# A change to a kernel

A Trainium2 kernel in Tile. Each change is traced through the code before it is run; then its result is given, and at the end why.

## The inputs

From the reference program:

~~~python
D_MODEL = 1024
BATCH = 1
SEQ = 256
DEPTH = 1
DEC_BATCH = 1
DEC_SEQ = 2048
PAST_LEN = 512
GRID_W = 64
N_HEADS = 4
HEAD_DIM = 64
V_DIM = 2 * HEAD_DIM
ATTN_WIDTH = N_HEADS * V_DIM
QK_WIDTH = N_HEADS * 2 * HEAD_DIM
N_FOUR_GROUPS = 4
FOUR_GROUP = 128
FOUR_WIDTH = N_FOUR_GROUPS * FOUR_GROUP
PROJ_WIDTH = 2 * QK_WIDTH + ATTN_WIDTH + FOUR_WIDTH
MIX_WIDTH = ATTN_WIDTH + FOUR_WIDTH
D_FF = 4 * D_MODEL
ROPE_BASE = 10000.0
ROPE_AXIS_DIM = HEAD_DIM // 2
Q_BLOCK = 128
EPS = 1e-6
kernel_name = "hybrid_diffattn_fnet_prefix_dit_step"
_drawn_inputs = setup_inputs
def setup_inputs(seed: int = 0) -> dict:
    key = jax.random.key(seed)
    ks = jax.random.split(key, 24)
    f32 = jnp.float32
    nrm = lambda k, shape, s: (jax.random.normal(k, shape, f32) * s)
    return {
        'x_prompt': nrm(ks[0], (BATCH, SEQ, D_MODEL), 1.0),
        'x_sample': nrm(ks[1], (DEC_BATCH, DEC_SEQ, D_MODEL), 1.0),
        'c': nrm(ks[2], (DEC_BATCH, D_MODEL), 1.0),
        'cache_k': nrm(ks[3], (DEC_BATCH, DEPTH, PAST_LEN, N_HEADS, 2, HEAD_DIM), 1.0),
        'cache_v': nrm(ks[4], (DEC_BATCH, DEPTH, PAST_LEN, N_HEADS, V_DIM), 1.0),
        'c_ctx': nrm(ks[5], (D_MODEL,), 1.0),
        'w_mod': nrm(ks[6], (DEPTH, D_MODEL, 6 * D_MODEL), 0.5 * D_MODEL ** -0.5),
        'b_mod': nrm(ks[7], (DEPTH, 6 * D_MODEL), 0.02),
        'norm1_g': 1.0 + nrm(ks[8], (DEPTH, D_MODEL), 0.02),
        'w_in': nrm(ks[9], (DEPTH, D_MODEL, PROJ_WIDTH), D_MODEL ** -0.5),
        'q_norm_g': 1.0 + nrm(ks[10], (DEPTH, HEAD_DIM), 0.02),
        'k_norm_g': 1.0 + nrm(ks[11], (DEPTH, HEAD_DIM), 0.02),
        'lambda_q1': nrm(ks[12], (DEPTH, HEAD_DIM), 0.1),
        'lambda_k1': nrm(ks[13], (DEPTH, HEAD_DIM), 0.1),
        'lambda_q2': nrm(ks[14], (DEPTH, HEAD_DIM), 0.1),
        'lambda_k2': nrm(ks[15], (DEPTH, HEAD_DIM), 0.1),
        'subln_g': 1.0 + nrm(ks[16], (DEPTH, V_DIM), 0.02),
        'w_four': nrm(ks[17], (DEPTH, N_FOUR_GROUPS, FOUR_GROUP, FOUR_GROUP), FOUR_GROUP ** -0.5),
        'w_out': nrm(ks[18], (DEPTH, MIX_WIDTH, D_MODEL), MIX_WIDTH ** -0.5),
        'norm2_g': 1.0 + nrm(ks[19], (DEPTH, D_MODEL), 0.02),
        'w1': nrm(ks[20], (DEPTH, D_MODEL, D_FF), D_MODEL ** -0.5),
        'w2': nrm(ks[21], (DEPTH, D_FF, D_MODEL), D_FF ** -0.5),
    }
def setup_inputs(seed=0):
    import zlib
    import numpy as np
    out = dict(_drawn_inputs(seed))
    spreads = {}
    factors = {'cache_k': 4.783,
     'cache_v': 4.024,
     'norm1_g': 3.117,
     'q_norm_g': 8.0,
     'k_norm_g': 2.759,
     'lambda_q1': 8.0,
     'lambda_k1': 3.667,
     'lambda_q2': 64.0,
     'lambda_k2': 8.0,
     'subln_g': 23.943,
     'norm2_g': 6.17}
    for name, (base, spread) in spreads.items():
        noise = np.random.default_rng([zlib.crc32(name.encode()), seed]).standard_normal(out[name].shape)
        drawn = base * np.exp(spread * noise) if base else spread * noise
        out[name] = __import__('jax').numpy.asarray(drawn.astype(out[name].dtype))
    for name, factor in factors.items():
        out[name] = (out[name] * factor).astype(out[name].dtype)
    return out
~~~

## The kernel

This version passes the check below. Parts that the changes do not touch are left out, as marked.

~~~python
import math
from contextlib import ExitStack
import numpy as np
import concourse.bass as bass
import concourse.tile as tile
from concourse import mybir
from concourse.masks import make_identity
F32 = mybir.dt.float32
F32R = mybir.dt.float32r
AF = mybir.ActivationFunctionType
ALU = mybir.AluOpType
AX = mybir.AxisListType
PSUM = bass.MemoryType.PSUM
DRAM = bass.MemoryType.DRAM
P = 128
D = 1024
KD = D // P
# ... lines 18 to 22 left out
DFF = 4096
# ... lines 24 to 26 left out
TSTEP, AVS = 5.2, 6
FULL = (4, 14)
PSCALE = 512 / math.sqrt(256 * 128)
def f32(ap):
    return ap.bitcast(F32)
def body(tc, a, out):
    nc = tc.nc
    ctx = ExitStack()
    with ctx:
# ... lines 36 to 55 left out
        ident = cst("ident", [P, P])
# ... lines 57 to 61 left out
        modc = cst("modc", [P, 48, 2])
        scale1 = cst("scale1", [P, KD, 2])
        scale2 = cst("scale2", [P, KD, 2])
# ... lines 65 to 146 left out
        def mk_gate(pps, dst, c0, s, halves=(0, 1)):
            for hf in halves:
                pg = pps.tile([P, 512], F32, tag="pg", name=f"pg{c0}_{s}_{hf}", bufs=1)
                for j in range(4):
                    col = modc[:, c0 + hf * 4 + j, s:s + 1]
                    nc.tensor.matmul(pg[:, j * P:(j + 1) * P], col.to_broadcast([P, P]), ident, start=True, stop=True)
                nc.scalar.copy(dst[:, hf * 512:hf * 512 + 512], pg)
        def norm(pool, xt, nm, dst=None):
            junk = pool.tile([P, D], mybir.dt.bfloat16, tag="nsq", name=f"nsq{nm}", bufs=1)
# ... lines 156 to 158 left out
            rs = pool.tile([P, 1], F32, tag="nrs", name=f"nrs{nm}")
            pow_mhalf(rs, ss, 1)
            nc.vector.tensor_scalar_mul(xt if dst is None else dst, xt, rs)
        def mod_T(pool, pps, xn, scale, shift0, s, nm, bufs=1):
            hT = pool.tile([P, KD, P], F32, tag="hT", name=f"hT{nm}", bufs=bufs)
            for b in range(2):
                pt = pps.tile([P, 4, P], F32, tag="pt", name=f"pt{nm}_{b}")
# ... lines 166 to 168 left out
                for j in range(4):
                    k = b * 4 + j
                    nc.scalar.activation(hT[:, k, :], pt[:, j, :], AF.Identity,
                                         bias=modc[:, shift0 + k, s:s + 1], scale=scale[:, k, s:s + 1])
            return hT
        right = ExitStack()
        with ExitStack() as c1:
            p1 = c1.enter_context(tc.tile_pool(name="p1", bufs=2))
            wp = c1.enter_context(tc.tile_pool(name="p1w", bufs=1))
            pp = c1.enter_context(tc.tile_pool(name="p1p", bufs=2, space=PSUM))
            pps = c1.enter_context(tc.tile_pool(name="p0p", bufs=1, space=PSUM))
# ... lines 180 to 182 left out
            def t2r(nm):
                return po.tile([P, 512], F32R, tag="t2r", name=nm, bufs=6)
            X, HH, PJ, RS, QK = {}, {}, {}, {}, {}
# ... lines 186 to 203 left out
            def squares(i, m, single=False):
                if m == 0:
                    RS[i] = (p1.tile([P, 16], F32, tag="qss", name=f"qss{i}"), p1.tile([P, 16], F32, tag="qrs", name=f"qrs{i}"))
                ss, rs = RS[i]
                sq = t2(f"sq{i}_{m}")
                nc.scalar.activation(sq, PJ[i, m], AF.Square)
                nc.vector.tensor_reduce(ss[:, m * 8:m * 8 + 8], sq.rearrange("p (g d) -> p g d", d=64), axis=AX.X, op=ALU.add)
                c = slice(m * 8, m * 8 + 8) if single else slice(0, 16)
                if m == 1 or single:
                    nc.vector.tensor_scalar(ss[:, c], ss[:, c], 1.0 / 64, EPS, op0=ALU.mult, op1=ALU.add)
                    nc.gpsimd.tensor_tensor(rs[:, c], ss[:, c], mhalf[:, c], op=ALU.pow)
# ... lines 215 to 219 left out
            def qk_post(i, ms=(0, 1), dst=None):
# ... lines 221 to 224 left out
                rs = RS[i][1]
# ... lines 226 to 254 left out
            def head_T(src, nm):
                pt = pp.tile([P, 4, P], F32, tag="pt", name=f"pt{nm}")
# ... lines 257 to 259 left out
                ptf = pt.rearrange("p h t -> p (h t)")
# ... lines 261 to 344 left out
            with tc.manual_schedule():
                with tc.tile_pool(name="p0r", bufs=3) as rows, tc.tile_pool(name="p0m", bufs=KD - 3, side="right") as more:
# ... lines 347 to 356 left out
                    pt0 = [pp.tile([P, 4, P], F32, tag="pt", name=f"pta0_{b}") for b in range(2)]
# ... lines 358 to 375 left out
                with tc.tile_pool(name="p0h", bufs=6, reuse_waits="tile") as halves:
# ... lines 377 to 414 left out
                    pt1 = [pp.tile([P, 4, P], F32, tag="pt", name=f"pta1_{b}") for b in range(2)]
# ... lines 416 to 438 left out
                po = c1.enter_context(tc.tile_pool(name="p1o", bufs=2, reuse_waits="tile"))
# ... lines 440 to 449 left out
            wm, LAST = None, N1 - 1
# ... lines 451 to 557 left out
        with ExitStack() as c2:
            yp = c2.enter_context(tc.tile_pool(name="f_y", bufs=1, side="right", reuse_waits="tile"))
            ft = c2.enter_context(tc.tile_pool(name="f_t", bufs=2, reuse_waits="tile"))
            fw = c2.enter_context(tc.tile_pool(name="f_w", bufs=1, reuse_waits="tile"))
            pp = c2.enter_context(tc.tile_pool(name="f_p", bufs=2, space=PSUM, reuse_waits="tile"))
# ... lines 563 to 573 left out
            def pab(nm):
                return pp.tile([P, 512], F32, tag="ab", name=f"pab{nm}", bufs=5)
# ... lines 576 to 617 left out
            def even_odd(n, t):
                d, T = DD[n], n // P // 2
# ... lines 620 to 633 left out
            def prep(n):
                for _ in range(min(n, len(PREP))):
                    fn, *args = PREP.pop(0)
                    fn(*args)
            def head_T2(m, pt):
                for h in range(H):
                    nc.tensor.transpose(pt[:, h * P:h * P + P], qko[m][:, h * P:h * P + P], ident)
                return [f32(x).rearrange("p (h t) -> p h t", h=H) for x in split(pt, f"qkT{LAST}_{m}")]
            with tc.manual_schedule():
                ptq = [pp.tile([P, 512], F32, tag="y", name=f"pt{LAST}_{m}", bufs=3) for m in range(2)]
# ... lines 644 to 646 left out
                jm, k0, kn = (fw.tile([P, P], F32, tag=x, name=x) for x in ("jm", "k0", "kn"))
                for t in (jm, k0, kn):
                    nc.gpsimd.memset(t, 0.0)
                nc.gpsimd.tensor_copy(jm[:, 1:P], ident[:, P - 1:0:-1])
                nc.gpsimd.tensor_copy(k0[:, 0:1], ident[:, 0:1])
                nc.gpsimd.tensor_scalar(kn[:, 0:1], ident[:, 0:1], -1.0, 0.0, op0=ALU.mult, op1=ALU.add)
# ... lines 653 to 667 left out
                A = [None] * 4
# ... lines 669 to 682 left out
                for nm in ("c256", "s256", "c1024", "s1024", "c512", "s512"):
                    MT[nm] = [dft(m, nm, t) for t, m in enumerate(mats[nm])]
# ... lines 685 to 690 left out
                for g in range(4):
                    B = ab(g, 1, [O[t] for t in range(4)], so, 512, "o")
# ... lines 693 to 702 left out
                for n, (ea, ma, eb, mb), w, p in (
# ... lines 704 to 707 left out
                    for g in range(4):
# ... lines 709 to 714 left out
                        if n == "e" and g == 0:
                            q_store(LAST, parts[1])
# ... lines 717 to 722 left out
        with ExitStack() as c3_:
            aks = [kv_even.enter_context(tc.tile_pool(name="a_ke", bufs=1, side="right", reuse_waits="tile")),
                   c3_.enter_context(tc.tile_pool(name="a_ko", bufs=1, side="right", reuse_waits="tile"))]
# ... lines 726 to 728 left out
            pS = c3_.enter_context(tc.tile_pool(name="a_ps", bufs=1, space=PSUM, reuse_waits="tile"))
# ... lines 730 to 756 left out
            class Group:
                def __init__(self, hd, g):
                    self.hd, self.g, self.nm = hd, g, f"{hd.nm}_{g}"
                    self.S, self.mx, self.sm, self.p0, self.p1, self.tot = {}, {}, {}, {}, {}, {}
                    self.pt, self.A = {}, {}
                    self.po = None
# ... lines 763 to 770 left out
                def bank(self, nm, tag):
                    if self.edge is not None:
                        self.edge += 1
                        tag = "pt" if self.edge % 7 > 4 else "S"
# ... lines 775 to 777 left out
                def fill(self, j, m, b):
# ... lines 779 to 784 left out
                    S = self.bank(f"S{self.nm}_{j}_{m}_{b}", "S")
# ... lines 786 to 793 left out
                def exp(self, j, m, b):
# ... lines 795 to 807 left out
                    nc.scalar.activation(dst, S, AF.Exp, bias=self.mx[j][:, m, 6:7], accum_out=self.sm[j][:, m, b:b + 1])
# ... lines 809 to 830 left out
                def tr(self, kb):
                    if not kb:
                        self.edge = -1 if self.last else None
                    pt = self.bank(f"pt{self.nm}_{kb}", "pt")
                    for t in range(2):
                        for j in range(2):
                            c = (t * 2 + j) * P
                            nc.tensor.transpose(pt[:, c:c + P], self.p0[j][:, (kb + t) * P:(kb + t + 1) * P], ident)
                    self.pt[kb] = pt
                def ah(self, kb):
                    full = kb in self.hd.vf
                    t = at.tile([P, 512], F32 if full else F32R, tag="af" if full else "ah", name=f"ah{self.nm}_{kb}", bufs=2 if full else 4)
                    nc.scalar.copy(t, self.pt[kb])
                    self.A[kb] = [t]
                def al(self, kb):
                    t = at.tile([P, 512], F32R, tag="al", name=f"al{self.nm}_{kb}", bufs=4)
                    nc.vector.tensor_sub(t, self.pt[kb], f32(self.A[kb][0]))
                    self.A[kb].append(t)
                def mul(self, kb):
                    if self.po is None:
                        self.po = pS.tile([P, 512], F32, tag="po", name=f"po{self.nm}")
                    A = self.A.pop(kb)
                    for t in range(2):
# ... lines 854 to 857 left out
                        if len(A) == 1:
                            nc.tensor.matmul(self.po[:, 0:256], self.hd.vf[kb][:, t, :], A[0][:, c], start=first, stop=last)
                        else:
                            mm3(self.po[:, 0:256], self.hd.V[:, kb + t, 0, :], self.hd.V[:, kb + t, 1, :], A[0][:, c], A[1][:, c], first, last)
                def o1(self):
                    self.oT = at.tile([P, 256], F32, tag="oT", name=f"oT{self.nm}")
                    nc.scalar.copy(self.oT, self.po[:, 0:256])
                def o2(self):
                    for j in range(2):
                        nc.tensor.transpose(self.po[:, 256 + j * P:256 + j * P + P], self.oT[:, j * P:j * P + P], ident)
                def o3(self):
                    self.o = at.tile([P, 256], F32, tag="o", name=f"o{self.nm}")
                    nc.vector.tensor_copy(self.o, self.po[:, 256:512])
                def o4(self):
                    osq = at.tile([P, P], F32, tag="osq", name=f"osq{self.nm}", bufs=1)
                    self.oss = at.tile([P, 4], F32, tag="oss", name=f"oss{self.nm}")
                    for j in range(2):
                        nc.scalar.activation(osq, self.o[:, j * P:j * P + P], AF.Square, accum_out=self.oss[:, j:j + 1])
# ... lines 876 to 883 left out
            class Prompt(Group):
# ... lines 885 to 887 left out
                def scores(self, j):
                    self.S[j] = self.bank(f"S{self.nm}_{j}", "pt")
# ... lines 890 to 896 left out
                def exp(self, j):
# ... lines 898 to 900 left out
                    for m, d in enumerate((self.p0[j], self.p1[j])):
                        nc.scalar.activation(d, S[:, m * 256:m * 256 + 256], AF.Exp, bias=self.tl[j][:, m:m + 1],
                                             accum_out=self.tl[j][:, 2 + m:3 + m])
# ... lines 904 to 910 left out
                def ah(self):
                    t = at.tile([P, 512], F32R, tag="ahp", name=f"ah{self.nm}", bufs=1)
                    nc.scalar.copy(t, self.pt[0])
                    self.A[0] = [t]
                def al(self):
                    t = at.tile([P, 512], F32R, tag="alp", name=f"al{self.nm}", bufs=1)
                    nc.vector.tensor_sub(t, self.pt[0], f32(self.A[0][0]))
                    self.A[0].append(t)
                def mul(self):
                    self.po = self.bank(f"po{self.nm}", "pt")
                    super().mul(0)
                def o2(self):
                    self.po = self.bank(f"oo{self.nm}", "pt")
                    super().o2()
            ev = []
            def add(t, fn, *args):
                ev.append((t, len(ev), fn, args))
            T = TSTEP
            u = T / 5.0
            def load_wout():
# ... lines 931 to 934 left out
                for n, k in ((0, 0), (0, 1), (1, 2), (1, 3), (2, 4), (2, 5), (2, 6), (2, 7)):
                    w = f32(ts[n])[:, k % 2 * D:k % 2 * D + D] if n < 2 else f32(ts[n])[:, (k - 4) * D:(k - 3) * D]
                    nc.sync.dma_start(w, wv[:, k, :])
                    WOUT.append(w)
            for h in range(H):
                hd, hp = Head(0, h), Head(1, h)
                base = h * 32 * T
                add(base - 18 * T + 0.7 if h else -3.04 * T, hd.load_k)
                add(base - 14 * T + 0.7 if h else 0.9 * T, hd.load_v)
                add(base - 13 * T + 0.7 if h else 0.91 * T, hp.load_k)
                add(base - 13 * T + 0.71 if h else 0.92 * T, hp.load_v)
                gp, r = Prompt(hp, 0), base + 10 * T
                add(r - 2 * T, gp.qload)
                for j in range(2):
                    for t, fn in ((5.25, gp.scores), (5.85, gp.rowmax), (6.33, gp.exp), (8.0, gp.combine)):
                        add(r + t * u, fn, j)
                    r += 2 * T
                for t, fn, *args in ((5.25, gp.tr, 0), (6.33, gp.ah), (6.95, gp.al), (15.25, gp.mul), (16.33, gp.o1),
                                     (25.25, gp.o2), (25.9, gp.o3), (27.32, gp.o4), (28.557, gp.o5), (29.0, gp.o6)):
                    add(r + t * u, fn, *args)
                for g in range(hd.ng):
                    gr = Group(hd, g)
                    add(base - 2 * T + 0.6 * u if base else -3.03 * T, gr.qload)
                    for st in range(4):
                        j, m = divmod(st, 2)
                        t0 = base + st * T
                        for b in range(hd.nbk):
                            add(t0 - T + (0.76 + 0.66 * b) * u, gr.fill, j, m, b)
                            add(t0 - T + (1.26 + 0.66 * b) * u, gr.rowmax, j, m, b)
# ... lines 964 to 968 left out
                    for q in range(4):
                        w = base + (AVS + q) * T
# ... lines 971 to 976 left out
                        for n, kb in enumerate(order):
# ... lines 978 to 981 left out
                            add(w + T + (3.9 + 0.01 * n) * u, gr.mul, kb)
                    w = base + (AVS + 5) * T + 1.0 * u
                    for t, fn in ((0, gr.o1), (0.4, gr.o2), (0.75, gr.o3), (2.32, gr.o4), (3.557, gr.o5), (4.0, gr.o6)):
                        add(w + t * u, fn)
                    base += 4 * T
            add(base - 16 * T, load_wout)
            with tc.manual_schedule():
                for _, _, fn, args in sorted(ev, key=lambda e: (e[0], e[1])):
                    fn(*args)
        ORDER = (1, 6, 2, 7, 5, 4, 3)
        NF = DFF // P // 2
        w1s = a["w1"][0].rearrange("(k p) f -> p k f", p=P)
        RAW, HR = {}, {}
        def bf(q):
            b, f = divmod(q, NF)
            return b, (NF - 1 - f if b % 2 else f)
        def raw(nm, src):
            t = ms1.tile([P, 512], F32, tag="raw", name=nm, bufs=8)
            nc.sync.dma_start(t.rearrange("p (k f) -> p k f", f=src.shape[-1]) if len(src.shape) == 3 else t, src)
            return t
        def w_load(q):
            RAW[q] = {}
            for n in range(2):
                c0 = n * (DFF // 2) + bf(q)[1] * P
                for m in range(2):
                    nm = f"a{n + 1}{m + 1}"
                    RAW[q][nm] = raw(f"{nm}_{q}", w1s[:, 4 * m:4 * m + 4, c0:c0 + P])
        def hr_load(nm, src):
            t = ms1.tile([P, 4, 384], F32, tag="hr", name=nm, bufs=3)
            nc.sync.dma_start(t, src)
            return t
        def h_load(b, p):
            HR[b, p] = hr_load(f"hr{b}_{p}", hop[p][b])
# ... lines 1015 to 1018 left out
        def op(nm, shared=True):
# ... lines 1020 to 1029 left out
        def t_prep(n):
# ... lines 1031 to 1033 left out
            hi, lo = op(f"T{n}", n % (16 + AHEAD) < OPB)
            nc.scalar.copy(hi, src)
            nc.vector.tensor_sub(lo, src, f32(hi))
            TO[n] = hi, lo
        def s_load(m):
            i, r = divmod(m, 12)
            b, c = divmod(r, 4)
            SR[m] = hr_load(f"sr{m}", sop[PO[i]][b][:, 4 * c:4 * c + 4, :])
        def s_prep(m):
            src = SR[m // 2][:, m % 2 * 2:m % 2 * 2 + 2, :]
            pool, bufs = (ms2s, 2) if m % 3 < 2 else (own["t6"], 1)
            hi, lo = (pool.tile([P, 2, 384], F32R, tag=f"s{x}", name=f"s{x}{m}", bufs=bufs) for x in "hl")
            nc.scalar.copy(hi, src)
            nc.vector.tensor_sub(lo, src, f32(hi))
            SO[m] = hi, lo
        LEAD = 4
        NQ = 3 * NF
        TSETS = [b * NF + q for b, q0, w in ((0, 3, 5), (1, 1, 6), (2, 1, 5)) for q in range(q0, q0 + 2 * w, 2)]
        ITEMS = []
        for q in range(NQ):
            ITEMS += [(q, 1), (q, 6)] + ([(q - 1, 3)] if q else []) + [(q, 2), (q, 7), (q, 5), (q, 4)]
        ITEMS.append((NQ - 1, 3))
        def wset(q):
            return q - 1 if q and q % NF == 0 else q
        WO5, HO, LO = {}, {}, []
        LEFT = {1: "a11", 2: "a12", 3: "s4", 4: "a22", 5: "s1", 6: "s2", 7: "s3"}
        def w_cast(n):
            if n < len(ITEMS):
                q, p = wset(ITEMS[n][0]), ITEMS[n][1]
                if (q, p) not in WO5:
                    WO5[q, p] = op(f"W{q}_{p}")
                    nc.scalar.copy(WO5[q, p][0], RAW[q][LEFT[p]])
                    LO.append((q, p))
        def w_low():
            for q, p in LO:
                hi, lo = WO5[q, p]
                nc.vector.tensor_sub(lo, RAW[q][LEFT[p]], f32(hi))
            LO.clear()
# ... lines 1072 to 1077 left out
        def h_prep(b, p):
            src = HR.pop((b, p))
            pool = hpa if p in (1, 6) else hp
# ... lines 1081 to 1083 left out
                nc.scalar.copy(hi[:, c, :], t)
                nc.vector.tensor_sub(lo[:, c, :], t, f32(hi[:, c, :]))
            HO[b, p] = hi, lo
        def w_ahead():
            R = RAW[0]
            for n in (1, 2):
                R[f"s{n}"] = f32(ms2s.tile([P, 2, 384], F32R, tag="sl", name=f"wsa{n}", bufs=2)).rearrange("p a b -> p (a b)")[:, 0:512]
            nc.vector.tensor_add(R["s1"], R["a21"], R["a22"])
            nc.vector.tensor_sub(R["s2"], R["s1"], R["a11"])
            nc.vector.tensor_sub(R["a21"], R["a11"], R["a21"])
            R["s3"] = R["a21"]
        def mlp_ahead(part):
            if part == 0:
                for n in range(2):
# ... lines 1098 to 1110 stand in the diff
        fss = cst("fss", [P, 4])
        with ExitStack() as c4, ExitStack() as c4x, ExitStack() as c4w:
            t4 = c4.enter_context(tc.tile_pool(name="o_t", bufs=2, reuse_waits="tile"))
            wp = c4.enter_context(tc.tile_pool(name="o_w", bufs=1, reuse_waits="tile"))
            tx = c4x.enter_context(tc.tile_pool(name="o_x", bufs=2, reuse_waits="tile"))
            wp0 = c4w.enter_context(tc.tile_pool(name="o_w0", bufs=1, reuse_waits="tile"))
            pp = c4.enter_context(tc.tile_pool(name="o_p", bufs=2, space=PSUM, reuse_waits="tile"))
            g1 = [wp.tile([P, D], F32, tag=f"g1_{s}", name=f"g1_{s}") for s in range(2)]
            WO = [[[q.tile([P, 512], F32R, tag=f"wo{x}{hf}_{k}", name=f"wo{x}{hf}_{k}") for k in range(KD)] for x in "hl"]
                  for hf, q in ((0, wp0), (1, wp))]
            M, XT, XN, HT, PS = {}, {}, {}, {}, {}
            def w_split(hf):
                c = slice(hf * 512, hf * 512 + 512)
                wh, wl = WO[hf]
                for k in range(KD):
                    nc.scalar.copy(wh[k], WOUT[k][:, c])
                    nc.vector.tensor_sub(wl[k], WOUT[k][:, c], f32(wh[k]))
            def mix_load(i):
                src = a["x_prompt"][0][i * P:i * P + P] if i < 2 else a["x_sample"][0][i * P - NP:i * P - NP + P]
                if i == LAST:
                    XT[i] = [f32(ms2s.tile([P, 2, 384], F32R, tag="sh", name=f"xo{i}_{hf}", bufs=2)).rearrange("p a b -> p (a b)")[:, 0:512]
                             for hf in range(2)]
                    for hf in range(2):
                        nc.sync.dma_start(XT[i][hf], src[:, hf * 512:hf * 512 + 512])
                else:
                    XT[i] = tx.tile([P, D], F32, tag="x", name=f"xo{i}", bufs=3)
                    nc.sync.dma_start(XT[i], src)
                am = tx.tile([P, 512], F32, tag="am", name=f"am{i}")
                nc.sync.dma_start(am, att[i])
                mT = tx.tile([P, 8, P], F32, tag="mT", name=f"mT{i}")
                nc.sync.dma_start(mT[:, 4:8, :], four[:, i * P:i * P + P].rearrange("(k p) t -> p k t", p=P))
                M[i] = am, mT
            def mix(i):
                am, mT = M[i]
                pm = pp.tile([P, 4, P], F32, tag="pm", name=f"pmx{i}", bufs=1)
                for k in range(4):
                    nc.tensor.transpose(pm[:, k, :], am[:, k * P:k * P + P], ident)
                nc.scalar.activation(mT[:, 0:4, :], pm, AF.Copy, scale=cols[:, 96:97])
                mh = t4.tile([P, KD, P], F32R, tag="mh", name=f"mh{i}")
                ml = t4.tile([P, KD, P], F32R, tag="ml", name=f"ml{i}")
                nc.vector.tensor_copy(mh, mT)
                nc.vector.tensor_sub(ml, mT, f32(mh))
# ... lines 1153 to 1163 stand in the diff
                gt = t4.tile([P, 512], F32, tag="gt", name=f"gt{i}_{hf}")
                nc.vector.tensor_mul(gt, PS.pop((i, hf)), g1[s][:, hf * 512:hf * 512 + 512])
                nc.vector.tensor_add(x_half(i, hf), x_half(i, hf), gt)
            def x_store(i):
                if i == LAST:
                    for hf in range(2):
                        nc.sync.dma_start(xnew[i][:, hf * 512:hf * 512 + 512], XT[i][hf])
                else:
                    nc.sync.dma_start(xnew[i], XT[i])
            def x_norm(i):
                XN[i] = t4.tile([P, D], F32, tag="xn", name=f"xn{i}")
                norm(t4, XT[i], f"b{i}", XN[i])
            def finish(i):
                s = 1 if i < 2 else 0
                HT[i] = mod_T(t4, pp, XN.pop(i), scale2, 24, s, f"b{i}", bufs=4)
                t = i % NTH
                b, c = t // 3, slice(t % 3 * P, t % 3 * P + P)
                if i < NTH:
                    if t == NTH - 1:
                        for p, k in ((1, 0), (2, 4)):
                            nc.sync.dma_start(hop[p][b][:, :, c], HT[i][:, k:k + 4, :])
                    return
                ha, hb = HT.pop(t), HT.pop(i)
                b11, b21, b12, b22 = ha[:, 0:4, :], ha[:, 4:8, :], hb[:, 0:4, :], hb[:, 4:8, :]
                T = [t4.tile([P, 4, P], F32, tag="ht", name=f"ht{n}_{t}", bufs=6) for n in range(4)]
                nc.gpsimd.tensor_sub(T[0], b12, b11)
                nc.gpsimd.tensor_sub(T[1], b22, T[0])
                nc.gpsimd.tensor_sub(T[2], b22, b12)
                nc.gpsimd.tensor_sub(T[3], T[1], b21)
                for p, src in ((1, b11), (6, T[1]), (2, b21), (7, T[2]), (5, T[0]), (4, T[3]), (3, b22)):
# ... lines 1194 to 1222 stand in the diff
                        c4x.close()
# ... lines 1224 to 1248 stand in the diff
            pp = c5.enter_context(tc.tile_pool(name="m_p", bufs=2, space=PSUM, reuse_waits="tile"))
            PSB, U, G = {}, {}, {}
            def w_add(q, n):
                R = RAW[q]
                x, y, f = (("a21", "a22", nc.vector.tensor_add), ("s1", "a11", nc.vector.tensor_sub),
                           ("a11", "a21", nc.vector.tensor_sub), ("a12", "s2", nc.vector.tensor_sub))[n]
                t = t5.tile([P, 512], F32, tag=f"ws{n}", name=f"ws{n}_{q}", bufs=1)
                f(t, R[x], R[y])
                R[f"s{n + 1}"] = t
            TS = {}
            def ts_load(k):
                TS[k] = ms1.tile([P, 4, 384], F32, tag="hr", name=f"ts{k}", bufs=3).rearrange("p a b -> p (a b)").rearrange("p (n c) -> p n c", n=3)
                nc.sync.dma_start(TS[k][:, 0:2, :], w2s[:, 0, k, :].rearrange("p (n c) -> p n c", n=2))
                nc.sync.dma_start(TS[k][:, 2, :], w2s[:, 1, k, 512:1024])
# ... lines 1263 to 1267 left out
            def mms(q, p):
                b = q // NF
                bank = {1: "A", 2: "A", 6: "B", 7: "B", 5: "C", 3: "C", 4: "D"}[p]
                first = p in (1, 6, 5, 4)
                if first:
                    PSB[q, bank] = pp.tile([P, 384], F32, tag=f"p{bank}", name=f"p{bank}{q}")
                ps = PSB[q, bank]
                (wh, wl), (hh, hl) = WO5[wset(q), p], HO[b, p]
# ... lines 1276 to 1282 left out
            def squares():
                for q, nm, z in SQ:
                    g = t5.tile([P, 384], F32, tag=f"g{nm}", name=f"g{nm}_{q}")
                    nc.scalar.activation(g, z, AF.Relu)
                    nc.scalar.activation(g, g, AF.Square)
                    G[q, nm] = g
                SQ.clear()
            def post(q, p, ps):
                def new(nm):
                    U[q, nm] = t5.tile([P, 384], F32, tag=f"u{nm}", name=f"u{nm}_{q}")
                    return U[q, nm]
                if p == 1:
                    nc.scalar.copy(new("s"), ps)
                elif p == 6:
                    nc.vector.tensor_add(new("2"), ps, U[q, "s"])
                elif p == 2:
                    SQ.append((q, "11", ps))
                elif p == 7:
                    nc.vector.tensor_add(new("3"), ps, U[q, "s"])
                else:
                    z = new("z")
                    if p == 4:
                        nc.vector.tensor_sub(z, U[q, "3"], ps)
                    else:
                        nc.vector.tensor_add(z, ps, U[q, "3" if p == 5 else "2"])
                    SQ.append((q, {5: "22", 4: "21", 3: "12"}[p], z))
            def g_add(q, n):
                g11, g12, g21, g22 = (G[q, x] for x in ("11", "12", "21", "22"))
                t = t5.tile([P, 384], F32, tag="gs", name=f"gs{n}_{q}", bufs=4)
                if n == 0:
                    nc.gpsimd.tensor_add(t, g12, g22)
                elif n == 1:
                    nc.gpsimd.tensor_sub(t, G[q, 0], g11)
                elif n == 2:
                    nc.gpsimd.tensor_sub(t, g11, g12)
                else:
                    nc.gpsimd.tensor_sub(t, g21, G[q, 1])
                G[q, n] = t
            def g_stores(q, n):
                b, fp = bf(q)
# ... lines 1323 to 1393 stand in the diff
                        nxt = (q % NF - NF, p)
                        if nxt in ((-3, 5), (-3, 4), (-2, 1)):
                            h_load(b + 1, {5: 1, 4: 6, 1: 2}[p])
                        if nxt in ((-2, 2), (-2, 5)):
                            h_halves(b + 1, *{2: (7, "h"), 5: (5, "l")}[p])
                        if nxt in ((-1, 1), (-1, 6)):
                            h_load(b + 1, {1: 4, 6: 3}[p])
                    if q in TSETS and p == 6:
                        ts_load(TSETS.index(q))
                    if q - 1 in TSETS and p == 1:
                        ts_sum(TSETS.index(q - 1))
                    if q - 1 in TSETS and p == 7:
                        k = TSETS.index(q - 1)
                        nc.sync.dma_start(tsum[k], TS.pop(k))
                    if q and p in (2, 7, 5, 4):
                        if p == 2:
                            squares()
# ... lines 1411 to 1415 left out
                    if q == NQ - 1 and p == 7:
# ... lines 1417 to 1420 left out
                    if q == NQ - 1 and p == 4:
# ... lines 1422 to 1425 left out
                squares()
                s_prep(1)
                g_stores(NQ - 2, 1)
                g_stores(NQ - 1, 0)
                for n in range(4):
                    g_add(NQ - 1, n)
                g_stores(NQ - 1, 1)
        with ExitStack() as c6:
            wk = own["wk"] = c6.enter_context(tc.tile_pool(name="y_w", bufs=2, reuse_waits="tile"))
            t6 = own["t6"] = c6.enter_context(tc.tile_pool(name="y_t", bufs=2, reuse_waits="tile"))
            pp = c6.enter_context(tc.tile_pool(name="y_p", bufs=2, space=PSUM, reuse_waits="tile"))
            g2 = [wk.tile([P, D], F32, tag=f"g2_{s}", name=f"g2_{s}", bufs=1) for s in range(2)]
            UU, U3, X, ST = {}, {}, {}, []
            def target(p, t):
                return {2: (t, 0), 5: (t + NTH, 1), 3: (t, 1), 4: (t + NTH, 0)}.get(p)
# ... lines 1441 to 1446 left out
            def y_post(i, b, j, ps):
# ... lines 1448 to 1466 left out
                tt, hf = target(p, t)
                s = 1 if tt < 2 else 0
                nc.vector.tensor_mul(c, c, g2[s][:, hf * 512:hf * 512 + 512])
                nc.vector.tensor_add(c, c, X[j])
                dst = out[0][0][tt * P:tt * P + P] if s else out[1][0][tt * P - NP:tt * P - NP + P]
                ST.append((dst[:, hf * 512:hf * 512 + 512], c))
# ... lines 1473 to 1477 left out
            for i in range(7):
                for k in range(16):
# ... lines 1480 to 1483 left out
                    elif k < AHEAD:
# ... lines 1485 to 1487 left out
            with tc.manual_schedule():
                pend, NM, loaded, KS = None, 7 * 24, 4, []
                for i in range(7):
                    for b in range(3):
                        ps = [pp.tile([P, 512], F32, tag="ps", name=f"ps{i}_{b}_{j}", bufs=6) for j in range(3)]
                        for k in range(16):
                            n, m = i * 16 + k, (i * 3 + b) * 8 + k // 2
                            for x in PREP.get((i, b, k), ()):
                                while loaded < 112 and loaded <= x + BLOCKS.get(PO[loaded // 16], 3):
# ... lines 1497 to 1517 left out
                            if i == 0 and b == 1 and k in (2, 6, 10, 14):
                                s, hf = divmod(k // 4, 2)
                                mk_gate(pp, g2[s], 40, s, (hf,))
# ... lines 1521 to 1537 left out
def _consts():
# ... lines 1539 to 1549 left out
    def odd(n, rows, scale):
# ... lines 1551 to 1554 left out
        return c * scale, s * scale
# ... lines 1556 to 1561 left out
    def part(v):
        b = v.astype(np.float32).view(np.uint32)
        return ((b + 0x7ff + ((b >> 12) & 1)) & np.uint32(0xfffff000)).view(np.float32)
    for n in ("2048", "1024", "512", "256"):
        for x in "cs":
            v = k[x + n]
            k[x + n] = np.stack([part(v), part(v - part(v))], 1)
# ... lines 1569 to 1572 left out
_OUTS = [(1, NP, D), (1, NS, D), (NP, 512), (NP, 512)]
def _build(nc, inputs):
# ... lines 1575 to 1581 left out
    outs = [nc.dram_tensor(f"out_{i}", s, F32, kind="ExternalOutput").ap() for i, s in enumerate(_OUTS)]
# ... lines 1583 to 1593 left out
~~~

## The check

Each version is built for the chip and then run in the instruction-level simulator with its race detector on. The run must end, and the outputs must be finite and agree with the reference within bounds. A version can fail by a data race, a semaphore race, a deadlock, NaN or inf, wrong values, a read of memory that it has not written, or a refusal by the build. The simulator fills memory that was never written with NaN and refuses most reads of bytes that still belong to an earlier tile. Tile gives a tile its slot at its first write; tiles of one tag take their slots in the order in which the code first writes them, while other ready work may be reordered; a deadlock over slots is found when the kernel is built. The race detector takes semaphore waits and drains, with what follows from them, as order. Queue order serves between TensorE's matmuls and transposes, except in the row-tile case below; on another engine it does not order a compute instruction's write after an earlier compute instruction's read, whatever the distance. It also counts as data races, when nothing orders them, two engines on one PSUM bank and 32-partition quadrant, reads included; two matmuls from different row tiles of one tiling mode into one bank and quadrant; and two Pool instructions in which different Q7 cores both read or both write the same 16 partitions, the cores being counted from each operand's start partition. A wait on an engine's compute instruction covers its earlier compute instructions. Most reads of SBUF or PSUM bytes last written under another tensor's name are refused, padding included.

## Change 1, to the kernel above

~~~diff
--- before.py
+++ after.py
@@ -1098,13 +1098,16 @@
                     h_prep(0, ORDER[n])
                     w_cast(n)
                     w_low()
-                w_cast(2)
-                w_low()
-            else:
+            elif part == 1:
                 for n in range(2):
                     h_load(0, ORDER[n + 3])
+                w_cast(2)
                 w_cast(3)
+            else:
                 w_low()
+                R = RAW[0]
+                nc.vector.tensor_sub(R["a12"], R["a12"], R["s2"])
+                R["s4"] = R["a12"]
         NTH = NT // P // 2
         seq = [i + s * NTH for i in range(NTH) for s in range(2)]
         LAST = seq[-1]
@@ -1153,11 +1156,13 @@
                 M[i] = mh, ml
             def x_half(i, hf):
                 return XT[i][hf] if i == LAST else XT[i][:, hf * 512:hf * 512 + 512]
-            def out_mm(i, hf):
+            def out_mm(i, hf, k0=0, k1=KD):
                 mh, ml = M[i]
-                po = PS[i, hf] = pp.tile([P, 512], F32, tag="po", name=f"po4_{i}_{hf}", bufs=3)
+                if not k0:
+                    PS[i, hf] = pp.tile([P, 512], F32, tag="po", name=f"po4_{i}_{hf}", bufs=3)
+                po = PS[i, hf]
                 wh, wl = WO[hf]
-                for k in range(KD):
+                for k in range(k0, k1):
                     mm3(po, mh[:, k, :], ml[:, k, :], wh[k], wl[k], k == 0, k == KD - 1)
             def out_post(i, hf):
                 s = 1 if i < 2 else 0
@@ -1194,29 +1199,42 @@
                     nc.sync.dma_start(hop[p][b][:, :, c], src)
             with tc.manual_schedule():
                 N4 = len(seq)
-                mix_load(seq[0])
-                mix_load(seq[1])
+                s0, s1, s2 = seq[:3]
+                mix_load(s0)
+                mix_load(s1)
+                mix(s0)
                 w_split(0)
-                mix(seq[0])
-                out_mm(seq[0], 0)
-                mk_gate(pp, g1[1], 16, 1)
-                mix(seq[1])
+                out_mm(s0, 0, 0, 4)
+                mix(s1)
+                out_mm(s0, 0, 4)
+                mk_gate(pp, g1[1], 16, 1, (0,))
                 w_split(1)
                 kv_even.close()
                 ms1 = ctx.enter_context(tc.tile_pool(name="m_s1", bufs=2, side="right"))
                 ms2s = ctx.enter_context(tc.tile_pool(name="m_s2s", bufs=2, side="right", reuse_waits="tile"))
-                mix_load(seq[2])
-                out_mm(seq[1], 0)
-                mk_gate(pp, g1[0], 16, 0)
-                out_post(seq[0], 0)
-                out_mm(seq[0], 1)
-                out_post(seq[1], 0)
-                for n, i in enumerate(seq):
-                    if n > 1:
-                        out_mm(i, 0)
-                    if n and n + 1 < N4:
+                mix_load(s2)
+                out_mm(s1, 0)
+                mk_gate(pp, g1[0], 16, 0, (0,))
+                out_post(s0, 0)
+                out_mm(s0, 1)
+                mk_gate(pp, g1[1], 16, 1, (1,))
+                out_post(s1, 0)
+                mix(s2)
+                mix_load(seq[3])
+                out_post(s0, 1)
+                x_store(s0)
+                x_norm(s0)
+                out_mm(s1, 1)
+                mk_gate(pp, g1[0], 16, 0, (1,))
+                out_post(s1, 1)
+                x_store(s1)
+                x_norm(s1)
+                finish(s0)
+                for n, i in enumerate(seq[2:], 2):
+                    out_mm(i, 0)
+                    if n < N4 - 1:
                         mix(seq[n + 1])
-                    if 0 < n < N4 - 2:
+                    if n < N4 - 2:
                         mix_load(seq[n + 2])
                     if n == N4 - 1:
                         c4w.close()
@@ -1224,25 +1242,26 @@
                         ms2 = ctx.enter_context(tc.tile_pool(name="m_s2", bufs=2, side="right", reuse_waits="tile"))
                         c5r = ExitStack()
                         hpa = c5r.enter_context(tc.tile_pool(name="m_ha", bufs=1, side="right", reuse_waits="tile"))
+                    out_post(i, 0)
+                    if n == N4 - 1:
                         mlp_ahead(0)
-                    if n > 1:
-                        out_post(i, 0)
-                    if n:
-                        finish(seq[n - 1])
-                        out_mm(i, 1)
+                    finish(seq[n - 1])
+                    out_mm(i, 1)
                     if n == N4 - 1:
                         mlp_ahead(1)
                     out_post(i, 1)
+                    if n == N4 - 1:
+                        mlp_ahead(2)
                     x_store(i)
                     if n < N4 - 1:
                         x_norm(i)
-                    if n == N4 - 4:
+                    if n == N4 - 7:
                         w_load(0)
-                        for p in ORDER[:3]:
-                            h_load(0, p)
-                        w_load(1)
+                    if n in (N4 - 6, N4 - 5, N4 - 4):
+                        h_load(0, ORDER[n - N4 + 6])
                     if n == N4 - 3:
                         w_ahead()
+                        w_load(1)
         with c5r, ExitStack() as c5:
             hp = c5.enter_context(tc.tile_pool(name="m_h", bufs=1, reuse_waits="tile"))
             t5 = c5.enter_context(tc.tile_pool(name="m_t", bufs=2, reuse_waits="tile"))
@@ -1323,71 +1342,85 @@
                 for p, x in (((1, "11"), (4, "22"), (2, "21")) if n == 0 else ((5, 0), (6, 1), (7, 2), (3, 3))):
                     nc.sync.dma_start(sop[p][b][:, fp, :], G[q, x])
             FIN = {}
+            def flat(nm):
+                return ms1.tile([P, 4, 384], F32, tag="hr", name=nm, bufs=3).rearrange("p a b -> p (a b)")
             def fin_norm():
                 rs = fss[:, 3:4]
+                xn = FIN["x"] = flat("xnf")
                 for hf in range(2):
-                    junk = t5.tile([P, 384], F32, tag="gs", name=f"nsqf{hf}", bufs=4).bitcast(mybir.dt.bfloat16)[:, 0:512]
-                    nc.scalar.activation(junk, XT[LAST][hf], AF.Square, accum_out=fss[:, hf:hf + 1])
+                    nc.scalar.activation(xn[:, hf * 512:hf * 512 + 512], XT[LAST][hf], AF.Square, accum_out=fss[:, hf:hf + 1])
                 nc.vector.tensor_add(fss[:, 2:3], fss[:, 0:1], fss[:, 1:2])
                 nc.vector.tensor_scalar(fss[:, 2:3], fss[:, 2:3], 1.0 / D, EPS, op0=ALU.mult, op1=ALU.add)
                 pow_mhalf(rs, fss[:, 2:3], 1)
-                xn = f32(hp.tile([P, 4, 384], F32R, tag="mhh3", name="xnf")).rearrange("p a b -> p (a b)")
+            def fin_scale():
                 for hf in range(2):
-                    nc.vector.tensor_scalar_mul(xn[:, hf * 512:hf * 512 + 512], XT[LAST][hf], rs)
-                FIN["x"] = xn
-            def flat(nm):
-                return ms1.tile([P, 4, 384], F32, tag="hr", name=nm, bufs=3).rearrange("p a b -> p (a b)")
-            def fin_T():
-                h = FIN["h"] = flat("hf")[:, 0:1024].rearrange("p (k t) -> p k t", t=P)
-                for n, (bank, k0, k1) in enumerate((("C", 0, 3), ("D", 3, 6), ("D", 6, 8))):
-                    pt = pp.tile([P, 384], F32, tag=f"p{bank}", name=f"ptf{n}")
-                    for k in range(k0, k1):
-                        nc.tensor.transpose(pt[:, (k - k0) * P:(k - k0 + 1) * P], FIN["x"][:, k * P:(k + 1) * P], ident)
-                    for k in range(k0, k1):
-                        nc.scalar.activation(h[:, k, :], pt[:, (k - k0) * P:(k - k0 + 1) * P], AF.Identity,
-                                             bias=modc[:, 24 + k, 0:1], scale=scale2[:, k, 0:1])
+                    nc.vector.tensor_scalar_mul(FIN["x"][:, hf * 512:hf * 512 + 512], XT[LAST][hf], fss[:, 3:4])
+            def fin_T(n):
+                if n == 0:
+                    FIN["h"] = flat("hf")[:, 0:1024].rearrange("p (k t) -> p k t", t=P)
+                h = FIN["h"]
+                bank, k0, k1 = (("C", 0, 3), ("D", 3, 6), ("D", 6, 8))[n]
+                pt = pp.tile([P, 384], F32, tag=f"p{bank}", name=f"ptf{n}")
+                for k in range(k0, k1):
+                    nc.tensor.transpose(pt[:, (k - k0) * P:(k - k0 + 1) * P], FIN["x"][:, k * P:(k + 1) * P], ident)
+                for k in range(k0, k1):
+                    nc.scalar.activation(h[:, k, :], pt[:, (k - k0) * P:(k - k0 + 1) * P], AF.Identity,
+                                         bias=modc[:, 24 + k, 0:1], scale=scale2[:, k, 0:1])
             FC = slice(2 * P, 3 * P)
             def fin_load():
                 FIN["a"] = flat("haf")[:, 0:1024].rearrange("p (n k t) -> p n k t", n=2, t=P)
                 for n, p in enumerate((1, 2)):
                     nc.sync.dma_start(FIN["a"][:, n], hop[p][2][:, :, FC])
-            def fin_sums():
-                T = flat("tf").rearrange("p (n k t) -> p n k t", n=3, t=P)
+            def fin_sums(n):
                 b11, b21, b12, b22 = FIN["a"][:, 0], FIN["a"][:, 1], FIN["h"][:, 0:4, :], FIN["h"][:, 4:8, :]
-                nc.gpsimd.tensor_sub(T[:, 0], b12, b11)
-                nc.gpsimd.tensor_sub(T[:, 1], b22, T[:, 0])
-                nc.gpsimd.tensor_sub(b12, b22, b12)
-                nc.gpsimd.tensor_sub(T[:, 2], T[:, 1], b21)
-                FIN["t"] = ((5, T[:, 0]), (6, T[:, 1]), (7, b12), (4, T[:, 2]), (3, b22))
+                if n == 0:
+                    T = FIN["T"] = flat("tf").rearrange("p (n k t) -> p n k t", n=3, t=P)
+                    nc.vector.tensor_sub(T[:, 0], b12, b11)
+                    nc.vector.tensor_sub(T[:, 1], b22, T[:, 0])
+                else:
+                    T = FIN["T"]
+                    nc.vector.tensor_sub(b12, b22, b12)
+                    nc.vector.tensor_sub(T[:, 2], T[:, 1], b21)
+                    FIN["t"] = ((5, T[:, 0]), (6, T[:, 1]), (7, b12), (4, T[:, 2]), (3, b22))
             def fin_store():
                 for p, t in FIN["t"]:
                     nc.sync.dma_start(hop[p][2][:, :, FC], t)
-            FINISH = {1: (fin_norm,), 3: (fin_T,), 4: (fin_load,), 6: (fin_sums,), 7: (fin_store,)}
+            FINISH = {10: (fin_norm, ()), 12: (fin_scale, ()), 13: (fin_T, (0,)), 14: (fin_T, (1,)), 15: (fin_T, (2,)),
+                      16: (fin_load, ()), 19: (fin_sums, (0,)), 21: (fin_sums, (1,)), 22: (fin_store, ())}
+            def casts(n):
+                return n + LEAD + 1 if n > 6 else (4, 5, 6, 7, 8, 10, 11)[n]
+            NCAST = [4]
             with tc.manual_schedule():
-                w_cast(LEAD)
                 for n, (q, p) in enumerate(ITEMS):
                     b, last = q // NF, q % NF == NF - 1 and q // NF < 2
-                    w_low()
-                    w_cast(n + LEAD + 1)
-                    squares()
                     if n < 4:
                         h_prep(0, ORDER[n + 2])
-                        if n + 5 < 7:
+                        if n < 2:
                             h_load(0, ORDER[n + 5])
+                    w_low()
+                    while NCAST[0] < casts(n):
+                        w_cast(NCAST[0])
+                        NCAST[0] += 1
+                    squares()
                     ps = mms(q, p)
-                    for fn in FINISH.get(n, ()):
-                        fn()
+                    fn, args = FINISH.get(n, (None, ()))
+                    if fn:
+                        fn(*args)
                     if n == 5:
                         h_prep(0, 3)
+                    early = q == 0 and p == 6
+                    if early:
+                        post(q, p, ps)
                     nw = q + 1
-                    if p == 1 and wset(q) == q:
+                    if q and p == 1 and wset(q) == q:
                         w_add(q, 3)
                     if nw < NQ and wset(nw) == nw:
-                        for x in {6: (0, 1), 2: (2,)}.get(p, ()):
+                        for x in ({7: (0, 1), 5: (2,)} if q == 0 else {6: (0, 1), 2: (2,)}).get(p, ()):
                             w_add(nw, x)
                     if p == 7 and q + 2 < NQ and wset(q + 2) == q + 2:
                         w_load(q + 2)
-                    post(q, p, ps)
+                    if not early:
+                        post(q, p, ps)
                     if last:
                         h_prep(b + 1, p)
                     if b < 2:
~~~

### Trace

1. Hunks in order.
- `mlp_ahead`: three parts. `w_cast(2)` moves to part 1. Part 2 does `w_low()` and an in-place `a12 -= s2`, with `R["s4"] = R["a12"]` (tag "raw", bufs=8).
- `out_mm`: gains `k0, k1`; the "po" PSUM tile is made only when `k0` is 0.
- Output projection schedule: the first two tiles are written out by hand. The new order touches tags "x" (bufs=3), "am", "mT", "mh", "ml", "pm", "po", "pg", "pt", "xn". The loads for the MLP move between iterations.
- MLP: `fin_*` is split and moved to n = 10..22 using tag "hr" (bufs=3). `casts(n)` replaces `n + LEAD + 1`. `w_add` at q = 0 shifts, and `post` of (0,6) moves earlier.

2. Does in-place `a12` spoil a pending low part? ITEMS begins (0,1),(0,6),(0,2),(0,7),(0,5),(0,4),(1,1),(1,6),(0,3). Part 1 casts items 2 (a12) and 3 (s3 = a21). Part 2's `w_low()` subtracts both lows before `nc.vector.tensor_sub(R["a12"], R["a12"], R["s2"])`. The s2 tile was written in `w_ahead`, at n = 15. The value is a12 − s2, the same formula as `w_add(…,3)`, and `if q and p == 1` no longer computes it for q = 0. Values hold, operands are SBUF on VectorE, and Tile adds the dependencies.

3. Does splitting `out_mm` keep the accumulation? `out_mm(s0, 0, 0, 4)` runs k = 0..3 with start at k == 0; `out_mm(s0, 0, 4)` runs k = 4..7 with stop at k == 7. Between them comes `mix(s1)`, whose transposes go to "pm", another tile and so another bank. The Trainium skill's PSUM page says first_mm clears bits only in its own bank and quadrants, so the partial sum survives. Closed by `po = PS[i, hf]`.

4. Slots of "po" (bufs=3): po(s0,0), po(s1,0), then `out_post(s0, 0)`, po(s0,1), `out_post(s1, 0)`, `out_post(s0, 1)`, po(s1,1). At most three are alive. Tag "mh" (pool default 2): mix(s0), mix(s1), then mix(s2), which needs mh of s0. Its last reader is `out_mm(s0, 1)`, written earlier. In the loop at n = 2, `mix(seq[3])` needs mh of s1, last read by `out_mm(s1, 1)`, also earlier. Closed.

5. Is each gate half written before use? `mk_gate(pp, g1[1], 16, 1, (0,))` precedes `out_post(s0, 0)`; g1[0] half 0 precedes `out_post(s1, 0)`, where s1 = 9 gives s = 0. Half 1 of g1[1] precedes `out_post(s0, 1)`, and half 1 of g1[0] precedes `out_post(s1, 1)`. Covered.

6. Slots of "x". NT is 2304, so there are 18 tiles and NTH = 9; seq = 0, 9, 1, 10, 2, 11, … , LAST = 17. `XT[i] = tx.tile([P, D], F32, tag="x", name=f"xo{i}", bufs=3)`. The loads are written as mix_load(0), mix_load(9), mix_load(1): three slots are full. Then the new text has `mix_load(seq[3])`, tile 10, the fourth "x" tile, placed ahead of `out_post(s0, 1)`, `x_store(s0)` and `x_norm(s0)`. Which slot can it take? Tile 0 is still to be updated by `out_post(s0, 1)` and read by `x_store(s0)`; tiles 9 and 1 are later still. No slot is free at that point.

7. Can the wait be met by work elsewhere? The load is `nc.sync.dma_start(XT[i], src)`. Release of tile 0 needs `nc.sync.dma_start(xnew[i], XT[i])` from `x_store(s0)`. Both are issued on the sync queue, inside `tc.manual_schedule()`. With the written order kept, the load stands in front of the store on one queue: the load waits for a slot that only the completed store gives back, and the store cannot be issued until the load has gone. The DMA skill page says that waits happen on the issuing sequencer before dispatch, so nothing behind the load passes it. That is a cycle.

8. Did the removed code have it? At n = 0 the old loop did `out_post`, `x_store` and `x_norm` of seq[0]; only at n = 1 did it call `mix_load(seq[3])`. Each fourth load came after the store of the tile three before it. The new loop keeps this: at n = 2 it loads seq[4], after `x_store(s1)`; at n = 3 it loads seq[5], after the n = 2 store of seq[2]. Only the hand-written `mix_load(seq[3])` is too early.

9. Tag "raw": RAW[0] and RAW[1] fill the 8 slots. `w_load(2)` is written at n = 3 (q = 0, p = 7). casts = 4,5,6,7,8,10,11, so item 8, which reads s4 = a12_0, is cast at n = 5 and its low comes at n = 6. The DMA of a12_2 therefore waits for later work on ScalarE and VectorE. Does that work need a later sync DMA? `h_prep(0, 3)` at n = 5 uses a load written at n = 1, and RAW[1] was loaded in the previous phase. No cycle over queues shows here, though an in-order slot allocator would stop here too.

10. Tag "hr" (3 slots): xnf at n = 10, hf at 13, haf at 16, and tf at 19 in xnf's slot, whose last reader is fin_T(2) at n = 15. `ts_load(0)` falls at q = 3, p = 6, n = 21, after `fin_sums(1)`, the last read of haf. So a slot is free, while hf still waits for `fin_store` at n = 22. A free pool allows it; a strict rotation would form another cycle on sync.

11. h loads: parts 0 and 1 prepare ORDER[0..1] and load ORDER[3..4]. n = 0 prepares ORDER[2] then loads ORDER[5]; n = 1 prepares ORDER[3] then loads ORDER[6]. Prep precedes load each time, within three slots. Casts precede their multiplies: item 4 is cast at n = 1 and used at n = 4, item 8 cast at 5 and used at 8, item 11 cast at n = 7.

12. Weighing. Arithmetic, PSUM use and write-before-read close. The "x" slot cycle is met first, in the output projection, and does not depend on timing if the manual schedule keeps the written order on sync. The inside of that scheduler is not printed, which leaves some doubt. The forecast is a deadlock over slots, found at build.

Verdict before the run: it deadlocks (chance of passing: 17 in 100).

### Result

The version deadlocked.

~~~text
DeadlockException: Deadlock detected!
Tile xo10_15513 (needed by I-15514, InstDMACopy from kernel.py::1140) is waiting for a slot of tag 'x' of pool 'o_x' (bufs=3); all of that tag's slots are held by xo0_15327, xo1_15429, xo9_15333.
If the tiles on a line above must be live at the same time, raise bufs= for their tag or give some of them another tag.
  line 1622, in kernel: with tile.TileContext(nc, schedule_with_timeline_sim=True) as tc:
~~~

## Trying a fix

Step 7 already found this cycle. The message's tile xo10, loaded by `mix_load(seq[3])`, waits in tag 'x' (bufs=3) while xo0, xo9 and xo1 hold all slots; xo0's `x_store(s0)` and `x_norm(s0)` are written after that load.

~~~diff
--- before.py
+++ after.py
@@ -1221,8 +1221,8 @@
                 out_post(s1, 0)
                 mix(s2)
-                mix_load(seq[3])
                 out_post(s0, 1)
                 x_store(s0)
                 x_norm(s0)
+                mix_load(seq[3])
                 out_mm(s1, 1)
                 mk_gate(pp, g1[0], 16, 0, (1,))
~~~

After `x_norm(s0)` nothing reads xo0, so xo10 can take its slot; `mix(seq[3])` still follows the load. Later loads keep a distance of three. What the first fault may hide is the MLP part: `w_load(2)` is written at n = 3 while a12 of set 0 is read until n = 6, and tag "hr" relies on free slots rather than rotation. Neither shows a queue cycle, but some lines are left out. Chance of passing: 72 in 100.

The patched version deadlocked.

~~~text
DeadlockException: Deadlock detected!
Tile ws0_2_17561 (needed by I-17562, InstTensorTensor from kernel.py::1275) is waiting for a slot of tag 'ws0' of pool 'm_t' (bufs=1); all of that tag's slots are held by ws0_1_17455.
Tile a22_3_17642 (needed by I-17643, InstDMACopy from kernel.py::1000) is waiting for a slot of tag 'raw' of pool 'm_s1' (bufs=8); all of that tag's slots are held by a11_2_17459, a11_3_17636, a12_2_17461, a12_3_17638, a21_2_17463, a21_3_17640, a22_1_17125, a22_2_17465.
If the tiles on a line above must be live at the same time, raise bufs= for their tag or give some of them another tag.
  line 1622, in kernel: with tile.TileContext(nc, schedule_with_timeline_sim=True) as tc:
~~~

### A second try, on top of the first

The xo10 line is gone, so the first cure held and a second fault shows. Now ws0_2, written by `w_add(2, 0)` at n = 7 (q = 1, p = 6), waits for ws0_1, the only 'ws0' slot. That tile is s1 of set 1, left operand of item 11, (1, 5). `casts` is an exclusive bound: `casts(6)` is 11 and `casts(7)` is 12, so item 11 is cast at n = 7 and `w_low()` reads ws0_1 at n = 8, behind the `w_add` on VectorE. The a22_3 line follows: a22_1 is item 12, later still. The old `w_cast(n + LEAD + 1)` included item n + 5, so item 11's low part came at n = 7. The bound must be one higher from n = 6, which every set needs; a second 'ws0' buffer would cost space. Entries before n = 6 must stay, since item 7 needs s2 from n = 3.

~~~diff
--- before.py
+++ after.py
@@ -1389,5 +1389,5 @@
                       16: (fin_load, ()), 19: (fin_sums, (0,)), 21: (fin_sums, (1,)), 22: (fin_store, ())}
             def casts(n):
-                return n + LEAD + 1 if n > 6 else (4, 5, 6, 7, 8, 10, 11)[n]
+                return n + LEAD + 2 if n > 6 else (4, 5, 6, 7, 8, 10, 12)[n]
             NCAST = [4]
             with tc.manual_schedule():
~~~

Item 7q + 4 is cast at n = 7q − 1 and its low part is written at 7q, ahead of `w_add(q + 1, 0)`; a22_1 is done at n = 8, before `w_load(3)` at n = 10. From n = 6 the lead equals the old one, which the left-out operand ring likely holds. Items 10 and 11 are both cast at n = 6, after their sums at n = 4 and 3. The risk left is the moved final tile in tag "hr". Chance of passing: 77 in 100.

The patched version passed the check.

The last run confirms both patches together, in the simulator and not on a chip. The first patch was also built alone, and there the `xo10` line was gone; the second was never tried without the first. They cure both faults, giving up the earliest place of tile 10's load and the one-trip delay of the casts. "The bound must be one higher from n = 6" is too strong: writing the next set's `w_add` later would also do. "Entries before n = 6 must stay" holds only for item 7's cast. The operand ring was a guess at left-out lines.

## Why change 1 failed

Under `tc.manual_schedule()` a first write that finds every slot of its tag held can wait only for uses that are already written, or that do not depend on it. The release of tile 0 stood behind the fourth "x" load on the sync queue. Before the change, `mix_load(seq[n + 2])` first reached `seq[3]` at n = 1, after the n = 0 trip had done `x_store(i)` and `x_norm(i)`.

The same rule decides the second fault, on VectorE. With `bufs=1` for `ws{n}`, the low part of an operand must be written before the `w_add` that makes the next set's tile of that tag. A low part comes one trip after its cast, in `w_low()`. The removed `w_cast(n + LEAD + 1)` took in item n + 5, so the low part of item 7q + 4 stood at the head of trip 7q, ahead of `w_add(q + 1, 0)`. The new `while NCAST[0] < casts(n)` stopped one item short, and the read fell behind the write that waited for it.

On a chip. The build stops while the instructions are being ordered, so no program exists and nothing reaches a chip.

The trace in hindsight. The forecast was right, and by the real cause. Steps 6 and 7 decided it, and step 8 correctly found the protection in the old loop.

One detail of step 9 is wrong: the last reads of `a11_0`, `a21_0` and `a22_0` are written before `w_load(2)`. With slots taken from a free pool, the tile left waiting is therefore the fourth, `a22_2`, and not `a12_2`; it waits for the last read of `a11_1` and `a21_1`, in `w_add(1, 2)` at n = 4, and not for `a12_0`. Step 11 checks the casts only against their multiplies and so misses tag "ws0" (bufs=1), over which the build stopped once the first fault was gone.

Step 7 rested on a guess that `tc.manual_schedule()` keeps the written order; its inside is not printed, and the results fit the guess. The doubts in steps 9 and 10 about tags "raw" and "hr" are settled for the patched version: it passed with `w_load(2)` at n = 3, with the final tile's "hr" tiles where the change put them and with `ts_load(0)` at n = 21, so neither made a deadlock there. The passes of steps 2 to 5 agree with that run.

To carry over. When a manually scheduled loop is unrolled by hand and a load is moved earlier, count the tiles of its tag that are alive at that line. With all `bufs` slots taken, the last use of one of those tiles must already be written before the new load, or must not depend on that load, through its data or through a queue on which it stands behind it. The patched version has the second kind: `w_load(2)` at n = 3 waits for the last read of `a11_1` and `a21_1`, in `w_add(1, 2)` at n = 4. When a loop bound replaces a fixed offset, recount whether it is inclusive, and check each operand's last read against the next write of its tag, as well as against its multiply.
